# Expert loop: odd passes take their token columns from on-chip activations by a one-hot matmul instead of an indirect gather

A Trainium2 kernel in raw Bass, reviewed for correctness before it was run.

## The reference

~~~python
import math
import jax, jax.numpy as jnp
from jax import lax
import numpy as np
D_MODEL = 1024
BATCH = 1
SEQ = 512
DEPTH = 2
HEAD_DIM = 64
N_TOK_HEADS = 12
TOK_W = N_TOK_HEADS * HEAD_DIM
N_MEM_HEADS = 4
MEM_W = N_MEM_HEADS * HEAD_DIM
MIX_W = TOK_W + MEM_W
N_MEM = 256
Q_BLOCK = 128
DECAY_LORA = 64
AAA_LORA = 64
GATE_LORA = 128
RWKV_SHIFT_W = 3 * TOK_W + DECAY_LORA + AAA_LORA + GATE_LORA
RWKV_IN_W = RWKV_SHIFT_W + MEM_W
FOX_IN_W = 4 * TOK_W + N_TOK_HEADS + MEM_W
N_EXPERTS = 64
TOP_K = 6
D_EXPERT = 256
D_SHARED = 256
ROUTED_SCALE = 2.5
EXPERT_BLOCK = 128
N_FOX_LAYERS = (DEPTH + 1) // 2
N_RWKV_LAYERS = DEPTH // 2
DEEPNORM_ALPHA = (2 * DEPTH) ** 0.25
DEEPNORM_BETA = (8 * DEPTH) ** -0.25
LN_EPS = 1e-5
GN_EPS = 64e-5
kernel_name = 'hybrid_fox_rwkv7_memxattn_moe_deepnorm'
def layer_norm(x, g, b):
    xf = x.astype(jnp.float32)
    mu = jnp.mean(xf, axis=-1, keepdims=True)
    var = jnp.mean(jnp.square(xf - mu), axis=-1, keepdims=True)
    return ((xf - mu) * lax.rsqrt(var + LN_EPS) * g + b).astype(x.dtype)
def token_shift(h):
    return jnp.pad(h[:, :-1], ((0, 0), (1, 0), (0, 0)))
def split_heads(t, n_heads):
    return t.reshape(t.shape[0], t.shape[1], n_heads, HEAD_DIM)
def memory_cross_attention(q_mem, k_mem, v_mem):
    B_, S_, _ = q_mem.shape
    q = split_heads(q_mem, N_MEM_HEADS)
    s = jnp.einsum('bshd,bmhd->bhsm', q, k_mem).astype(jnp.float32) * (HEAD_DIM ** -0.5)
    p = jax.nn.softmax(s, axis=-1).astype(v_mem.dtype)
    return jnp.einsum('bhsm,bmhd->bshd', p, v_mem).reshape(B_, S_, MEM_W)
def forgetting_attention(q, k, v, c):
    cT = jnp.swapaxes(c, 1, 2)
    scale = HEAD_DIM ** -0.5
    n_blocks = q.shape[1] // Q_BLOCK
    outs = []
    for blk in range(n_blocks):
        q0 = blk * Q_BLOCK
        q1 = q0 + Q_BLOCK
        s = jnp.einsum('bqhd,bkhd->bhqk', q[:, q0:q1], k[:, :q1]).astype(jnp.float32) * scale
        s = s + cT[:, :, q0:q1, None] - cT[:, :, None, :q1]
        causal = jnp.arange(q1)[None, :] <= jnp.arange(q0, q1)[:, None]
        s = jnp.where(causal, s, -jnp.inf)
        p = jax.nn.softmax(s, axis=-1).astype(v.dtype)
        outs.append(jnp.einsum('bhqk,bkhd->bqhd', p, v[:, :q1]))
    return jnp.concatenate(outs, axis=1)
def fox_mix(x, w_in, b_f):
    h = x @ w_in
    q, k, v, og, fl, q_mem = jnp.split(
        h, [TOK_W, 2 * TOK_W, 3 * TOK_W, 4 * TOK_W, 4 * TOK_W + N_TOK_HEADS], axis=-1)
    log_f = jax.nn.log_sigmoid((fl + b_f).astype(jnp.float32))
    c = jnp.cumsum(log_f, axis=1)
    o = forgetting_attention(split_heads(q, N_TOK_HEADS), split_heads(k, N_TOK_HEADS),
                             split_heads(v, N_TOK_HEADS), c)
    tok = o.reshape(x.shape[0], x.shape[1], TOK_W) * jax.nn.sigmoid(og)
    return tok.astype(x.dtype), q_mem
def wkv7_scan(r, w, k, v, a, b):
    B_, S_, H_, N_ = r.shape
    def step(state, inp):
        r_t, w_t, k_t, v_t, a_t, b_t = inp
        sa = jnp.einsum('bhij,bhj->bhi', state, a_t)
        state = (state * w_t[:, :, None, :] + sa[..., None] * b_t[:, :, None, :]
                 + v_t[..., None] * k_t[:, :, None, :])
        return state, jnp.einsum('bhij,bhj->bhi', state, r_t)
    xs = tuple(jnp.moveaxis(t, 1, 0) for t in (r, w, k, v, a, b))
    state0 = jnp.zeros((B_, H_, N_, N_), jnp.float32)
    _, y = lax.scan(step, state0, xs)
    return jnp.moveaxis(y, 0, 1)
def rwkv7_mix(x, w_in, mu, w0, w2, a0, a2, g2, k_k, k_a, r_k, lnx_g, lnx_b):
    B_, S_, _ = x.shape
    h = x @ w_in
    hs = h[..., :RWKV_SHIFT_W].astype(jnp.float32)
    hs = hs + mu * (token_shift(hs) - hs)
    r, k, v, wd, ad, gd = jnp.split(
        hs, [TOK_W, 2 * TOK_W, 3 * TOK_W, 3 * TOK_W + DECAY_LORA, 3 * TOK_W + DECAY_LORA + AAA_LORA], axis=-1)
    q_mem = h[..., RWKV_SHIFT_W:]
    w = -jax.nn.softplus(-(w0 + jnp.tanh(wd) @ w2)) - 0.5
    decay = jnp.exp(-jnp.exp(w))
    a = jax.nn.sigmoid(a0 + ad @ a2)
    g = jax.nn.sigmoid(gd) @ g2
    kk = split_heads(k * k_k, N_TOK_HEADS)
    kk = kk / jnp.maximum(jnp.sqrt(jnp.sum(kk * kk, axis=-1, keepdims=True)), 1e-12)
    k = k * (1.0 + (a - 1.0) * k_a)
    rh = split_heads(r, N_TOK_HEADS)
    kh = split_heads(k, N_TOK_HEADS)
    vh = split_heads(v, N_TOK_HEADS)
    ah = split_heads(a, N_TOK_HEADS)
    y = wkv7_scan(rh, split_heads(decay, N_TOK_HEADS), kh, vh, -kk, kk * ah)
    m = jnp.mean(y, axis=-1, keepdims=True)
    var = jnp.mean(jnp.square(y - m), axis=-1, keepdims=True)
    y = ((y - m) * lax.rsqrt(var + GN_EPS)).reshape(B_, S_, TOK_W) * lnx_g + lnx_b
    y = split_heads(y, N_TOK_HEADS) + jnp.sum(rh * kh * r_k, axis=-1, keepdims=True) * vh
    tok = y.reshape(B_, S_, TOK_W) * g
    return tok.astype(x.dtype), q_mem
def moe_ffn(x2, w_router, router_bias, w_gate, w_up, w_down, w_sh_gate, w_sh_up, w_sh_down):
    T = x2.shape[0]
    TK = T * TOP_K
    scores = jax.nn.sigmoid((x2 @ w_router).astype(jnp.float32))
    _, idx = lax.top_k(scores + router_bias.astype(jnp.float32), TOP_K)
    gate = jnp.take_along_axis(scores, idx, axis=1)
    gate = gate / jnp.sum(gate, axis=-1, keepdims=True) * ROUTED_SCALE
    e = idx.reshape(-1)
    tok = jnp.arange(TK, dtype=jnp.int32) // TOP_K
    gflat = gate.reshape(-1)
    counts = jnp.bincount(e, length=N_EXPERTS)
    padded = (counts + EXPERT_BLOCK - 1) // EXPERT_BLOCK * EXPERT_BLOCK
    ends = jnp.cumsum(padded)
    starts = ends - padded
    order = jnp.argsort(e)
    e_sorted = e[order]
    rank = jnp.arange(TK, dtype=jnp.int32) - (jnp.cumsum(counts) - counts)[e_sorted]
    dest = starts[e_sorted] + rank
    n_slots = TK + N_EXPERTS * EXPERT_BLOCK
    n_blocks = n_slots // EXPERT_BLOCK
    slot_tok = jnp.full((n_slots,), T, jnp.int32).at[dest].set(tok[order])
    slot_gate = jnp.zeros((n_slots,), jnp.float32).at[dest].set(gflat[order])
    block_exp = jnp.minimum(
        jnp.searchsorted(ends, jnp.arange(n_blocks, dtype=ends.dtype) * EXPERT_BLOCK, side='right'),
        N_EXPERTS - 1)
    x_pad = jnp.concatenate([x2, jnp.zeros((1, x2.shape[1]), x2.dtype)], axis=0)
    def body(acc, blk):
        tok_b, gate_b, eb = blk
        xb = x_pad[tok_b]
        hb = jax.nn.silu(xb @ w_gate[eb]) * (xb @ w_up[eb])
        yb = hb @ w_down[eb]
        return acc.at[tok_b].add((yb * gate_b[:, None]).astype(acc.dtype)), None
    acc, _ = lax.scan(body, jnp.zeros((T + 1, x2.shape[1]), x2.dtype),
                      (slot_tok.reshape(n_blocks, EXPERT_BLOCK),
                       slot_gate.reshape(n_blocks, EXPERT_BLOCK), block_exp))
    shared = (jax.nn.silu(x2 @ w_sh_gate) * (x2 @ w_sh_up)) @ w_sh_down
    return acc[:T] + shared
def setup_inputs(seed: int = 0) -> dict:
    key = jax.random.key(seed)
    ks = jax.random.split(key, 32)
    n = lambda k, shape: jax.random.normal(k, shape, jnp.float32)
    D = D_MODEL
    NF, NR = N_FOX_LAYERS, N_RWKV_LAYERS
    return {
        'x': n(ks[0], (BATCH, SEQ, D)),
        'mem': n(ks[1], (BATCH, N_MEM, D)),
        'mem_ln_g': 1.0 + 0.02 * n(ks[2], (D,)),
        'mem_ln_b': 0.02 * n(ks[3], (D,)),
        'w_mem_kv': n(ks[4], (D, 2 * MEM_W)) * D ** -0.5,
        'fox_w_in': n(ks[5], (NF, D, FOX_IN_W)) * D ** -0.5,
        'fox_b_f': 2.0 + 0.5 * n(ks[6], (NF, N_TOK_HEADS)),
        'rwkv_w_in': n(ks[7], (NR, D, RWKV_IN_W)) * D ** -0.5,
        'rwkv_mu': jax.random.uniform(ks[8], (NR, RWKV_SHIFT_W), jnp.float32),
        'rwkv_w0': -2.0 + 1.5 * n(ks[9], (NR, TOK_W)),
        'rwkv_w2': n(ks[10], (NR, DECAY_LORA, TOK_W)) * 0.5 * DECAY_LORA ** -0.5,
        'rwkv_a0': 0.5 * n(ks[11], (NR, TOK_W)),
        'rwkv_a2': n(ks[12], (NR, AAA_LORA, TOK_W)) * 0.5 * AAA_LORA ** -0.5,
        'rwkv_g2': n(ks[13], (NR, GATE_LORA, TOK_W)) * GATE_LORA ** -0.5,
        'rwkv_k_k': 1.0 + 0.1 * n(ks[14], (NR, TOK_W)),
        'rwkv_k_a': 1.0 + 0.1 * n(ks[15], (NR, TOK_W)),
        'rwkv_r_k': 0.1 * n(ks[16], (NR, N_TOK_HEADS, HEAD_DIM)),
        'rwkv_lnx_g': 1.0 + 0.02 * n(ks[17], (NR, TOK_W)),
        'rwkv_lnx_b': 0.02 * n(ks[18], (NR, TOK_W)),
        'w_out': n(ks[19], (DEPTH, MIX_W, D)) * MIX_W ** -0.5 * DEEPNORM_BETA,
        'ln1_g': 1.0 + 0.02 * n(ks[20], (DEPTH, D)),
        'ln1_b': 0.02 * n(ks[21], (DEPTH, D)),
        'w_router': n(ks[22], (DEPTH, D, N_EXPERTS)) * D ** -0.5,
        'router_bias': 0.01 * n(ks[23], (DEPTH, N_EXPERTS)),
        'w_exp_gate': n(ks[24], (DEPTH, N_EXPERTS, D, D_EXPERT)) * D ** -0.5,
        'w_exp_up': n(ks[25], (DEPTH, N_EXPERTS, D, D_EXPERT)) * D ** -0.5,
        'w_exp_down': n(ks[26], (DEPTH, N_EXPERTS, D_EXPERT, D)) * D_EXPERT ** -0.5 * DEEPNORM_BETA,
        'w_sh_gate': n(ks[27], (DEPTH, D, D_SHARED)) * D ** -0.5,
        'w_sh_up': n(ks[28], (DEPTH, D, D_SHARED)) * D ** -0.5,
        'w_sh_down': n(ks[29], (DEPTH, D_SHARED, D)) * D_SHARED ** -0.5 * DEEPNORM_BETA,
        'ln2_g': 1.0 + 0.02 * n(ks[30], (DEPTH, D)),
        'ln2_b': 0.02 * n(ks[31], (DEPTH, D)),
    }
def reference(x, mem, mem_ln_g, mem_ln_b, w_mem_kv, fox_w_in, fox_b_f, rwkv_w_in, rwkv_mu,
              rwkv_w0, rwkv_w2, rwkv_a0, rwkv_a2, rwkv_g2, rwkv_k_k, rwkv_k_a, rwkv_r_k,
              rwkv_lnx_g, rwkv_lnx_b, w_out, ln1_g, ln1_b, w_router, router_bias,
              w_exp_gate, w_exp_up, w_exp_down, w_sh_gate, w_sh_up, w_sh_down, ln2_g, ln2_b):
    B_, S_, D = x.shape
    kv = layer_norm(mem, mem_ln_g, mem_ln_b) @ w_mem_kv
    k_mem = split_heads(kv[..., :MEM_W], N_MEM_HEADS)
    v_mem = split_heads(kv[..., MEM_W:], N_MEM_HEADS)
    for i in range(DEPTH):
        j = i // 2
        if i % 2 == 0:
            tok, q_mem = fox_mix(x, fox_w_in[j], fox_b_f[j])
        else:
            tok, q_mem = rwkv7_mix(x, rwkv_w_in[j], rwkv_mu[j], rwkv_w0[j], rwkv_w2[j], rwkv_a0[j],
                                   rwkv_a2[j], rwkv_g2[j], rwkv_k_k[j], rwkv_k_a[j], rwkv_r_k[j],
                                   rwkv_lnx_g[j], rwkv_lnx_b[j])
        mem_out = memory_cross_attention(q_mem, k_mem, v_mem)
        mixed = jnp.concatenate([tok, mem_out.astype(tok.dtype)], axis=-1) @ w_out[i]
        x = layer_norm(DEEPNORM_ALPHA * x + mixed, ln1_g[i], ln1_b[i])
        ffn = moe_ffn(x.reshape(B_ * S_, D), w_router[i], router_bias[i], w_exp_gate[i], w_exp_up[i],
                      w_exp_down[i], w_sh_gate[i], w_sh_up[i], w_sh_down[i]).reshape(B_, S_, D)
        x = layer_norm(DEEPNORM_ALPHA * x + ffn, ln2_g[i], ln2_b[i])
    return x
_drawn_inputs = setup_inputs
def setup_inputs(seed=0):
    import zlib
    import numpy as np
    out = dict(_drawn_inputs(seed))
    spreads = {}
    factors = {'mem_ln_g': 5.24,
     'rwkv_w2': 3.202,
     'rwkv_k_k': 2.849,
     'rwkv_lnx_g': 4.712,
     'rwkv_lnx_b': 4.843}
    for name, (base, spread) in spreads.items():
        noise = np.random.default_rng([zlib.crc32(name.encode()), seed]).standard_normal(out[name].shape)
        drawn = base * np.exp(spread * noise) if base else spread * noise
        out[name] = __import__('jax').numpy.asarray(drawn.astype(out[name].dtype))
    for name, factor in factors.items():
        out[name] = (out[name] * factor).astype(out[name].dtype)
    return out
~~~

## The kernel before

This version passed the check below.

Parts that the change does not touch are left out, as marked.

~~~python
from contextlib import ExitStack
import numpy as np
import concourse.bass as bass
from concourse import mybir
F32, BF16, I32, U32 = mybir.dt.float32, mybir.dt.bfloat16, mybir.dt.int32, mybir.dt.uint32
ALU, ACT, AX = mybir.AluOpType, mybir.ActivationFunctionType, mybir.AxisListType
P = 128
D = 1024
T = 512
NT = T // P
KD = D // P
DEPTH = 2
HD = 64
NH = 12
NMH = 4
TOKW = NH * HD
MEMW = NMH * HD
NMEM = 256
E = 64
TOPK = 6
FE = 256
SLOTS = 64
PAIRS = E // 2
EXTRA = T // SLOTS - 1
MAX_PASSES = PAIRS + T * TOPK // SLOTS
NOBODY = 4096
PASS_STEPS = 2
BY_VECTOR = 3
BY_TENSOR = TOPK - BY_VECTOR
FIXED = 4
SORTED_PAIRS = PAIRS - FIXED // 2
ROUNDS = 5
ROUTED_SCALE = 2.5
ALPHA = (2 * DEPTH) ** 0.25
LN_EPS = 1e-5
BW = 32
BLOCKS = P // BW
GN_EPS = 64e-5
class Names:
    pass
class Chain:
    def __init__(self, eng, sem, start=0):
        self.eng, self.sem, self.n = eng, sem, start
    def inc(self, ins):
        ins.then_inc(self.sem, 1)
        self.n = self.n + 1
        return ins
    def __call__(self, ins):
        self.inc(ins)
        self.eng.wait_ge(self.sem, self.n)
class Phase(ExitStack):
# ... lines 52 to 54 left out
    def sem(self, name):
        self.sems.append(self.nc.alloc_semaphore(name=name))
# ... lines 57 to 65 left out
def constants(K, scope):
    nc = K.nc
    def sb(name, shape, dt=F32):
        return scope.enter_context(nc.sbuf_tensor(name, shape, dt))
# ... lines 70 to 92 left out
    K.gates = sb("gates", [P, NT, TOPK])
    K.plan_pair = sb("plan_pair", [1, MAX_PASSES + 4], I32)
    K.plan_level = sb("plan_level", [1, MAX_PASSES + 4], I32)
    K.plan_slot = sb("plan_slot", [1, MAX_PASSES + 4], I32)
    K.plan_end = sb("plan_end", [1, PAIRS], I32)
    K.plan_turns = sb("plan_turns", [1, 1], I32)
    K.plan_expert = sb("plan_expert", [1, E], I32)
    scratch = sb("iota_scratch", [P, T], I32)
    K.constants_made = scope.enter_context(nc.semaphore("constants_made"))
    def make(pool):
# ... lines 103 to 157 left out
class SharedDown:
    def __init__(self, K, L):
        self.room = scope = ExitStack()
        self.hidden = scope.enter_context(K.nc.sbuf_tensor(f"sh_h{L}", [P, 2, T], F32, side="right"))
        self.w = scope.enter_context(K.nc.sbuf_tensor(f"w_shd{L}", [P, 2, D], F32, side="right"))
        self.src = K.in_["w_sh_down"][L].rearrange("(j p) d -> p j d", p=P)
        self.loaded = scope.enter_context(K.nc.semaphore(f"w_shd{L}_loaded"))
    def load(self, eng):
        eng.dma_start(self.w[:], self.src).then_inc(self.loaded, 16)
def routed_experts_tables(K, L, shared):
    nc, X, XT, ident = K.nc, K.X, K.XT, K.ident
    B = K.banks
    with Phase(nc) as scope:
        def sb(name, shape, dt=F32):
            return scope.enter_context(nc.sbuf_tensor(f"{name}{L}", shape, dt))
# ... lines 173 to 182 left out
        top_f = sb("top_f", [P, NT, 8])
        hot = sb("hot", [P, NT * TOPK, E])
        hot_w = sb("hot_w", [P, NT * TOPK, E])
        mask = sb("mask", [P, NT, E])
# ... lines 187 to 220 left out
        with nc.Block() as block:
            @block.sync
            def _(sp):
# ... lines 224 to 227 left out
                shared.load(sp)
                sp.dma_start(K.x_rows.rearrange("(t p) d -> p t d", p=P), X[:]).then_inc(stored, 16)
                for i in range(2):
                    for m in range(3):
# ... lines 232 to 235 left out
            def _(pe):
                for k in range(KD):
                    if k >= 4:
                        pe.wait_ge(xt_a if k % 2 == 0 else xt_d, (k - 4) // 2 + 1)
                    for t in range(NT):
                        last = pe.transpose(B[k % 4][:, t * P:(t + 1) * P], K.Xk[:, t, k, :], ident[:])
                    last.then_inc(turned, 1)
                pe.wait_ge(loaded, 32)
# ... lines 244 to 296 left out
            def _(dve):
# ... lines 298 to 311 left out
                step(dve.tensor_copy(top_f[:], top_at[:]))
                hot4 = hot[:].rearrange("p (t j) e -> p t j e", t=NT)
                hotw4 = hot_w[:].rearrange("p (t j) e -> p t j e", t=NT)
                for t in range(NT):
# ... lines 316 to 360 left out
                step(dve.tensor_scalar_add(K.rank[:, :, 0:E], K.rank[:, :, 0:E], -1.0))
                cnt = B[5][:, NT * E:(NT + 1) * E].rearrange("p (i a) -> p i a", a=2)
                step(dve.tensor_reduce(most[:, :, 0], cnt, AX.X, ALU.max))
                step(dve.tensor_tensor(over[:], most[:].to_broadcast([P, PAIRS, EXTRA]), K.levels[:].unsqueeze(1).to_broadcast([P, PAIRS, EXTRA]), ALU.is_gt))
                step(dve.tensor_reduce(n_extra[:], over[:], AX.X, ALU.add))
                step(dve.tensor_scalar_add(n_extra[:], n_extra[:], 1.0))
                step(dve.tensor_tensor_scan(end[:], n_extra[:], n_extra[:], 0.0, ALU.add, ALU.bypass))
                step(dve.tensor_scalar(turn[:], K.iota_s[:, 0:MAX_PASSES].rearrange("p (k u) -> p k u", u=2)[:, :, 0],
                                       end[:, PAIRS - 1:PAIRS], None, ALU.is_lt))
                step(dve.tensor_reduce(gsum[:, 0, :], turn[:], AX.X, ALU.add))
                step.inc(dve.tensor_copy(K.plan_turns[:], gsum[0:1, 0, :]))
                step(dve.scalar_tensor_tensor(gsum[:, 1, :], gsum[:, 0, :], 2.0, end[:, PAIRS - 1:PAIRS], ALU.mult, ALU.subtract))
                step(dve.tensor_scalar(end[:, 1:PAIRS], end[:, 1:PAIRS], gsum[:, 1, :], None, ALU.add))
                step.inc(dve.tensor_copy(K.plan_end[:], end[0:1, :]))
                number = K.slot_cols[:, 0, 0, 0:1]
                step(dve.tensor_tensor(ended[:], end[:, 0:PAIRS - 1], number.to_broadcast([P, PAIRS - 1]), ALU.is_le))
                step(dve.tensor_reduce(plan[:, 0:1], ended[:], AX.X, ALU.add))
                step(dve.tensor_reduce(evens[:], ended[:, 0:PAIRS - 1:2], AX.X, ALU.add))
                step(dve.scalar_tensor_tensor(plan[:, 1:2], evens[:], 2.0, plan[:, 0:1], ALU.mult, ALU.subtract))
                step(dve.tensor_tensor(ended[:], ended[:], end[:, 0:PAIRS - 1], ALU.mult))
                step(dve.tensor_reduce(plan[:, 2:3], ended[:], AX.X, ALU.max))
                step(dve.tensor_tensor(plan[:, 2:3], number, plan[:, 2:3], ALU.subtract))
                dve.tensor_scalar_min(plan[:, 2:3], plan[:, 2:3], float(EXTRA)).then_inc(planned, 1)
                shared_hidden(0)
                dve.wait_ge(plan_turned, 1)
                for q, table in enumerate((K.plan_pair, K.plan_slot, K.plan_level)):
                    step.inc(dve.tensor_copy(table[:], B[4][0:1, q * P:q * P + MAX_PASSES + 4]))
                shared_hidden(1)
def load_expert(K, sp, L, e, slot, a, m):
    name = ("w_exp_gate", "w_exp_up", "w_exp_down")[m]
    src = K.in_[name].rearrange("l e r c -> (l e) r c")[bass.ds(L * E + e, 1)]
    src = src.rearrange("e (p k) f -> p (e k f)", p=P)
    sp.dma_start(K.W[:, slot, a, m, :], src).then_inc(K.w_gu[slot] if m < 2 else K.w_dn[slot], 16)
def expert_loop(K, L, shared, out=None, next_weights=None):
    nc, B, ident = K.nc, K.banks, K.ident
    with Phase(nc) as scope:
        def sb(name, shape, dt=F32):
            return scope.enter_context(nc.sbuf_tensor(f"{name}{L}", shape, dt))
        def sem(name):
            return scope.sem(f"experts{L}_{name}")
        xt_room = K.XT[:].rearrange("p k t -> p (k t)")
        onehot = [sb(f"onehot{s}", [P, NT, 2, SLOTS], BF16) for s in range(2)]
        tok_f = [sb(f"tok_f{s}", [P, 1]) for s in range(2)]
        tok = [sb(f"tok{s}", [P, 1], I32) for s in range(2)]
        ahead = [sb(f"ahead{s}", [P, 3], I32) for s in range(2)]
        row = [sb(f"row{s}", [P, 1], I32) for s in range(2)]
        xg = [xt_room[:, s * D:(s + 1) * D] for s in range(2)]
        xt = [xt_room[:, (2 + s) * D:(3 + s) * D].rearrange("p (k t) -> p k t", k=KD) for s in range(2)]
        y = [sb(f"y{s}", [P, D]) for s in range(2)]
        sig, gu, h = sb("sig", [P, FE]), sb("gu", [P, FE]), sb("h", [P, FE])
        ht = sb("ht", [P, 2, P])
        ending = Combination(K, L, scope, shared, out, next_weights)
        slots = B[4][:, 0:4]
        gate, up = B[2][:, 0:FE], B[7][:, 0:FE]
        cleared = sem("cleared")
        onehot_made, slots_made, index_made = sem("onehot_made"), sem("slots_made"), sem("index_made")
        gathered = [sem("gathered0"), sem("gathered1")]
        x_turned, xt_a, xt_d = sem("x_turned"), sem("xt_a"), sem("xt_d")
        gate_done, gate_up_done, sigmoid_done, hidden_done = sem("gate_done"), sem("gate_up_done"), sem("sigmoid_done"), sem("hidden_done")
        h_turned, ht_kept, down_done = sem("h_turned"), sem("ht_kept"), sem("down_done")
        y_a, y_d = sem("y_a"), sem("y_d")
        stored = [sem("stored0"), sem("stored1")]
        steps = sem("steps")
        def entry(eng, table, n, most):
            return eng.value_load(table[0:1, bass.ds(n, 1)] if not isinstance(n, int) else table[0:1, n:n + 1],
                                  min_val=0, max_val=most)
        def through(n, s):
            return 8 * (n - s) + 16
        def held(eng, value):
            return value if isinstance(value, int) else eng.to_reg(value)
        def loop(eng, body):
            for u in range(2):
                body(u, u)
            turns = eng.value_load(K.plan_turns[0:1, 0:1], min_val=PAIRS // 2, max_val=MAX_PASSES // 2)
            with eng.Fori(1, turns) as turn:
                for u in range(2):
                    body(turn * 2 + u, u)
        def one_hot(dve, s, n):
            pair, level = entry(dve, K.plan_pair, n, PAIRS - 1), entry(dve, K.plan_level, n, EXTRA)
            for t in range(NT):
                last = dve.tensor_tensor(
                    onehot[s][:, t], K.rank[:, t, bass.ds(pair * 2, 2)].unsqueeze(2).to_broadcast([P, 2, SLOTS]),
                    K.iota_s[:, bass.ds(level * SLOTS, SLOTS)].unsqueeze(1).to_broadcast([P, 2, SLOTS]), ALU.is_equal)
            last.then_inc(onehot_made, 1)
        def slot_rows(pe, s, n):
            pair = entry(pe, K.plan_pair, n, PAIRS - 1)
            wait_from(pe, index_made, n)
            pe.wait_ge(onehot_made, n + 1)
            for t in range(NT):
                last = pe.matmul(slots, onehot[s][:, t].rearrange("p a s -> p (a s)"),
                                 K.slot_cols[:, t, bass.ds(pair, 1), :].rearrange("p i c -> p (i c)"),
                                 start=(t == 0), stop=(t == NT - 1))
            last.then_inc(slots_made, 1)
        def index_rows(dve, s, dst, n, step):
            dve.wait_ge(slots_made, n + 1)
            wait_from(dve, gathered[s], through(n - 2, s))
            step(dve.tensor_scalar(tok_f[s][:], slots[:, 0:1], float(NOBODY), slots[:, 1:2], ALU.add, ALU.add))
            dve.tensor_copy(tok[s][:], tok_f[s][:])
            for a in range(2):
                half = slice(64 * a, 64 * a + 64)
                last = dve.tensor_tensor(dst[half, :], slots[half, 2 + a:3 + a], tok_f[s][half, :], ALU.add)
            last.then_inc(index_made, 1)
        def gather(pool, s, n):
            value = held(pool, n + 1)
            pool.wait_ge(cleared, 1)
            pool.wait_ge(index_made, value)
            pool.indirect_dma_start(out=xg[s], out_offset=None, in_=K.x_rows,
                                    in_offset=bass.IndirectOffsetOnAxis(ap=tok[s][:], axis=0),
                                    bounds_check=T - 1, oob_is_err=False).then_inc(gathered[s], 16)
        def turn_x(pe, s, n):
            pe.wait_ge(gathered[s], through(n, s))
            xk = xg[s].rearrange("p (q k) -> p k q", k=KD)
            for k in range(KD):
                ins = pe.transpose(B[k // 4][:, (k % 4) * P:(k % 4 + 1) * P], xk[:, k, :], ident[:])
                if k % 4 == 3:
                    ins.then_inc(x_turned, 1)
        def keep_xt(eng, s, n, half):
            eng.wait_ge(x_turned, 2 * n + 1 + half)
            dst = xt_room[:, (2 + s) * D + half * 512:(2 + s) * D + half * 512 + 512]
            if half == 0:
                eng.activation(dst, B[0][:], ACT.Copy).then_inc(xt_a, 1)
            else:
                eng.tensor_copy(dst, B[1][:]).then_inc(xt_d, 1)
        def gate_up(pe, s, n, pair, w):
            pe.wait_ge(K.w_gu[w], pair * 32 + (K.w_gu_base + 64 - 32 * w))
            pe.wait_ge(xt_a, n + 1)
            pe.wait_ge(xt_d, n + 1)
            wait_from(pe, hidden_done, n)
            for m, done in ((0, gate_done), (1, gate_up_done)):
                for k in range(KD):
                    for a in range(2):
                        last = pe.matmul((gate, up)[m][64 * a:64 * a + 64, :], xt[s][:, k, 64 * a:64 * a + 64],
                                         K.W[:, w, a, m, k * FE:(k + 1) * FE], start=(k == 0), stop=(k == KD - 1))
                last.then_inc(done, 1)
        def sigmoid(act, n):
            wait_from(act, hidden_done, n)
            act.wait_ge(gate_done, n + 1)
            act.activation(sig[:], gate, ACT.Sigmoid).then_inc(sigmoid_done, 1)
        def hidden(dve, n, step):
            dve.wait_ge(sigmoid_done, n + 1)
            step(dve.tensor_tensor(gu[:], sig[:], gate, ALU.mult))
            dve.wait_ge(gate_up_done, n + 1)
            dve.tensor_tensor(h[:], gu[:], up, ALU.mult).then_inc(hidden_done, 1)
        def turn_h(pe, n):
            pe.wait_ge(hidden_done, n + 1)
            hk = h[:].rearrange("p (q j) -> p j q", j=2)
            for j in range(2):
                last = pe.transpose(B[3][:, j * P:(j + 1) * P], hk[:, j, :], ident[:])
            last.then_inc(h_turned, 1)
        def keep_ht(dve, n):
            dve.wait_ge(h_turned, n + 1)
            dve.tensor_copy(ht[:].rearrange("p j t -> p (j t)"), B[3][:, 0:2 * P]).then_inc(ht_kept, 1)
        def down(pe, n, pair, w):
            pe.wait_ge(K.w_dn[w], pair * 16 + (K.w_dn_base + 32 - 16 * w))
            pe.wait_ge(ht_kept, n + 1)
# ... lines 516 to 522 left out
                                         K.W[:, w, a, 2, at:at + 512], start=(j == 0), stop=(j == 1))
                last.then_inc(down_done, 1)
        def keep_y(eng, s, n, half):
            wait_from(eng, stored[s], through(n - 2, s))
            eng.wait_ge(down_done, 2 * n + 1 + half)
            dst = y[s][:, half * 512:half * 512 + 512]
            if half == 0:
                eng.activation(dst, B[5][:], ACT.Copy).then_inc(y_a, 1)
            else:
                eng.tensor_copy(dst, B[6][:]).then_inc(y_d, 1)
        def scatter(pool, s, n):
            value = held(pool, n + 1)
            pool.wait_ge(cleared, 1)
            pool.wait_ge(y_a, value)
            pool.wait_ge(y_d, value)
            pool.indirect_dma_start(out=K.y_rows, out_offset=bass.IndirectOffsetOnAxis(ap=row[s][:], axis=0),
                                    in_=y[s][:], in_offset=None,
                                    bounds_check=TOPK * T - 1, oob_is_err=False).then_inc(stored[s], 16)
        with nc.Block() as block:
            @block.sync
            def _(sp):
                def refill(i, slot):
                    passes = sp.value_load(K.plan_end[0:1, bass.ds(i, 1)], min_val=1, max_val=MAX_PASSES)
                    experts = [sp.value_load(K.plan_expert[0:1, bass.ds(2 * i + 4 + a, 1)], min_val=0, max_val=E - 1) for a in range(2)]
                    used, used2 = held(sp, passes), held(sp, passes * 2)
                    sp.wait_ge(gate_done, 1)
                    sp.wait_ge(gate_done, used)
                    for a in range(2):
                        load_expert(K, sp, L, experts[a], slot, a, 0)
                    sp.wait_ge(gate_up_done, 1)
                    sp.wait_ge(gate_up_done, used)
                    for a in range(2):
                        load_expert(K, sp, L, experts[a], slot, a, 1)
                    sp.wait_ge(down_done, 2)
                    sp.wait_ge(down_done, used2)
                    for a in range(2):
                        load_expert(K, sp, L, experts[a], slot, a, 2)
                with sp.Fori(0, PAIRS // 2 - 1) as turn:
                    for u in range(2):
                        refill(turn * 2 + u, u)
                ending.load(sp)
            @block.gpsimd
            def _(pool):
                pool.memset(xg[0], 0.0)
                pool.memset(xg[1], 0.0).then_inc(cleared, 1)
                pool.wait_ge(cleared, 1)
                gather(pool, 0, 0)
                gather(pool, 1, 1)
                def one_pass(n, u):
                    read = held(pool, 2 * (n + 1))
                    pool.wait_ge(cleared, 1)
                    pool.wait_ge(x_turned, read)
                    gather(pool, u, n + 2)
                    scatter(pool, u, n)
                loop(pool, one_pass)
                turns = pool.value_load(K.plan_turns[0:1, 0:1], min_val=PAIRS // 2, max_val=MAX_PASSES // 2)
                all_stored, all_gathered = held(pool, turns * 16), held(pool, turns * 16 + 16)
                for s in range(2):
                    pool.wait_ge(cleared, 1)
                    pool.wait_ge(stored[s], all_stored)
                    pool.wait_ge(gathered[s], all_gathered)
                pool.memset(tok_f[0][:], 0.0).then_inc(ending.y_stored, 1)
            @block.tensor
            def _(pe):
                for n in range(3):
                    slot_rows(pe, n % 2, n)
                turn_x(pe, 0, 0)
                def one_pass(n, u):
                    pair, slot = entry(pe, K.plan_pair, n, PAIRS - 1), entry(pe, K.plan_slot, n, 1)
                    def from_slot(w):
                        gate_up(pe, u, n, pair, w)
                        turn_x(pe, 1 - u, n + 1)
                        turn_h(pe, n)
                        slot_rows(pe, 1 - u, n + 3)
                        down(pe, n, pair, w)
                    with pe.If(slot > 0):
                        from_slot(1)
                    with pe.Else():
                        from_slot(0)
                loop(pe, one_pass)
                ending.products(pe)
            @block.scalar
            def _(act):
                keep_xt(act, 0, 0, 0)
                def one_pass(n, u):
                    sigmoid(act, n)
                    keep_xt(act, 1 - u, n + 1, 0)
                    keep_y(act, u, n, 0)
                loop(act, one_pass)
                ending.scale(act)
            @block.vector
            def _(dve):
                step = Chain(dve, steps)
                one_hot(dve, 0, 0)
                one_hot(dve, 1, 1)
                for n in range(3):
                    index_rows(dve, n % 2, ahead[1][:, n:n + 1], n, step)
                    if n < 2:
                        one_hot(dve, n % 2, n + 2)
                keep_xt(dve, 0, 0, 1)
                start = step.n
                def one_pass(n, u):
                    step = Chain(dve, steps, start + n * PASS_STEPS)
                    hidden(dve, n, step)
                    keep_xt(dve, 1 - u, n + 1, 1)
                    keep_ht(dve, n)
                    wait_from(dve, stored[u], through(n - 2, u))
                    dve.wait_ge(index_made, n + 3)
                    dve.tensor_copy(row[u][:], ahead[1 - u][:, 0:1])
                    dve.tensor_copy(ahead[u][:, 0:2], ahead[1 - u][:, 1:3])
                    index_rows(dve, 1 - u, ahead[u][:, 2:3], n + 3, step)
                    one_hot(dve, u, n + 4)
                    keep_y(dve, u, n, 1)
                loop(dve, one_pass)
                ending.sums(dve)
    shared.room.close()
class Combination:
    def __init__(self, K, L, scope, shared, out, next_weights):
        def sb(name, shape):
            return scope.enter_context(K.nc.sbuf_tensor(f"{name}{L}", shape, F32))
        def sem(name):
            return scope.sem(f"combine{L}_{name}")
        self.K, self.shared, self.out, self.next_weights = K, shared, out, next_weights
        self.rows = K.arena.rearrange("p (t j d) -> p t j d", t=NT, j=TOPK)
        self.y = K.y_rows.rearrange("(j t p) d -> t p j d", j=TOPK, p=P)
        self.diagonal = sb("diagonal", [P, NT, BY_TENSOR, P])
        self.loaded_v = [sem(f"rows_v{t}") for t in range(NT)]
        self.loaded_t = [sem(f"rows_t{t}") for t in range(NT)]
        self.added, self.diagonals, self.summed, self.scaled, self.y_stored = (
            sem(n) for n in ("added", "diagonals", "summed", "scaled", "y_stored"))
        self.ln = LayerNorm(K, scope, f"ln2_{L}", K.in_["ln2_g"][L:L + 1, :], K.in_["ln2_b"][L:L + 1, :])
        self.tiles = TileTurner(K, scope, f"combine_tiles{L}", K.banks) if out is None else None
    def load(self, sp):
        K, ln = self.K, self.ln
        ln.load(sp)
        if self.next_weights is not None:
            self.next_weights.begin(sp)
        sp.wait_ge(self.y_stored, 1)
        for t in range(NT):
            sp.dma_start(self.rows[:, t, 0:BY_VECTOR], self.y[t][:, 0:BY_VECTOR]).then_inc(self.loaded_v[t], 16)
            sp.dma_start(self.rows[:, t, BY_VECTOR:TOPK], self.y[t][:, BY_VECTOR:TOPK]).then_inc(self.loaded_t[t], 16)
        if self.out is not None:
            for t in range(NT):
                sp.wait_ge(ln.done, 2 * (t + 1))
                sp.dma_start(self.out[0, t * P:(t + 1) * P, :], K.X[:, t, :]).then_inc(K.out_stored, 16)
            sp.wait_ge(K.out_stored, 16 * NT)
    def products(self, pe):
        B, shared = self.K.banks, self.shared
        pe.wait_ge(self.scaled, 1)
        pe.wait_ge(self.diagonals, 1)
        pe.wait_ge(shared.loaded, 16)
        for t in range(NT):
            for half in range(2):
                for j in range(2):
                    pe.matmul(B[2 * t + half][:], shared.hidden[:, j, t * P:(t + 1) * P], shared.w[:, j, half * 512:(half + 1) * 512],
                              start=(j == 0), stop=False)
        pe.wait_ge(self.diagonals, NT * BY_TENSOR)
        for t in range(NT):
            pe.wait_ge(self.loaded_t[t], 16)
            for half in range(2):
                for j in range(BY_TENSOR):
                    last = pe.matmul(B[2 * t + half][:], self.diagonal[:, t, j, :],
                                     self.rows[:, t, BY_VECTOR + j, half * 512:(half + 1) * 512],
                                     start=False, stop=(j == BY_TENSOR - 1))
                last.then_inc(self.summed, 1)
            if self.tiles is not None and t:
# ... lines 689 to 691 left out
    def sums(self, dve):
        K, X, B = self.K, self.K.X, self.K.banks
# ... lines 694 to 710 left out
    def scale(self, act):
        K = self.K
# ... lines 713 to 722 left out
class LayerNorm:
    def __init__(self, K, scope, name, g, b):
        nc = K.nc
        self.src = (g, b)
        self.g = scope.enter_context(nc.sbuf_tensor(f"{name}_g", [P, D], F32))
        self.b = scope.enter_context(nc.sbuf_tensor(f"{name}_b", [P, D], F32))
        self.stats = scope.enter_context(nc.sbuf_tensor(f"{name}_stats", [P, 2, 6], F32))
        self.mv = scope.enter_context(nc.sbuf_tensor(f"{name}_mv", [P, 2], F32))
        self.rstd = scope.enter_context(nc.sbuf_tensor(f"{name}_rstd", [P, 1], F32))
# ... lines 732 to 739 left out
    def normalize(self, dve, x, t):
# ... lines 741 to 746 left out
        step(dve.reciprocal(self.rstd[:], self.rstd[:]))
        ins = dve.tensor_scalar(x, x, self.mv[:, 0:1], self.rstd[:], ALU.subtract, ALU.mult)
        ins.then_inc(self.normal, 1)
        dve.wait_ge(self.normal, t + 1)
        if t == 0:
# ... lines 752 to 758 left out
class TileTurner:
# ... lines 760 to 764 left out
    def turn(self, pe, ln, t):
        pe.wait_ge(ln.done, 2 * t + 2)
        for half in range(2):
            bank = self.banks[2 * t + half]
            for q in range(4):
                last = pe.transpose(bank[:, q * P:(q + 1) * P], self.K.Xk[:, t, 4 * half + q, :], self.K.ident[:])
            last.then_inc(self.turned, 1)
    def parts(self, t, half):
# ... lines 773 to 805 left out
WC = 256
def fox_layer(K, L, j, make_constants):
# ... lines 808 to 814 left out
    HK = HD + 1
# ... lines 816 to 822 left out
    NM = NMEM // P
    M = room[:, 0:NM * D].rearrange("p (t d) -> p t d", t=NM)
    MT = room[:, NM * D:NM * D + KD * NMEM].rearrange("p (k t) -> p k t", k=KD)
    w_in = K.in_["fox_w_in"][j].rearrange("(p k) n -> p k n", k=KD)
    with Phase(nc) as scope:
        def sb(name, shape, dt=F32):
            return scope.enter_context(nc.sbuf_tensor(name, shape, dt))
        def sem(name):
            return scope.sem(f"foxin_{name}")
        NB = 4
# ... lines 833 to 852 left out
        MEM_AT = 8
        with nc.Block() as block:
# ... lines 855 to 976 left out
            def _(dve):
# ... lines 978 to 980 left out
                for t in range(NM):
                    ln.normalize(dve, M[:, t, :], t)
                for n in keep(dve, 1, False, kept_d):
                    if n == MEM_AT:
                        mem_turner.copy_odd(dve)
# ... lines 986 to 994 left out
                    if n == 6:
                        dve.wait_ge(c_made, 1)
                        dve.tensor_scalar_mul(cT[:], B[1][0:NH, :], -1.0).then_inc(c_kept, 1)
    pairs = [("tok", i) for i in range(NH // 2)] + [("mem", i) for i in range(NMH // 2)]
    with ExitStack() as scope:
        w_out = OutWeights(K, scope, L)
        attention(K, L, pairs, dict(qT=qT, kT=kT, v=v, sgT=sgT, qmT=qmT, probT=probT), w_out)
        output_projection(K, L, w_out)
class BlockSolver:
# ... lines 1004 to 1008 left out
    def take_room(self, scope):
        def sb(n, size):
            return scope.enter_context(self.K.nc.sbuf_tensor(f"solver_{n}{self.name}", [self.rows, size], F32, side="right"))
# ... lines 1012 to 1058 left out
def attention(K, L, pairs, d, w_out, solvers=None, bases=None, first_chunk=None):
    nc, B = K.nc, K.banks
    with Phase(nc) as scope:
        def sb(nm, shape, dt=F32):
            return scope.enter_context(nc.sbuf_tensor(f"att{L}_{nm}", shape, dt))
# ... lines 1064 to 1066 left out
        N, NP, PER = len(units), len(pairs), 2 * NT
        BUFS, AHEAD = 4, 3
        blocks = max(NT if kind == "tok" else NMEM // P for kind, i in pairs)
        prob = [sb(f"prob{s}", [P, blocks * P]) for s in range(BUFS)]
        probT = [d["probT"] if s == 0 and "probT" in d else sb(f"probT{s}", [P, 2, blocks, T])[:] for s in range(2)]
# ... lines 1072 to 1077 left out
        def n_blocks(n):
            j, t, e = units[n]
            return t + 1 if pairs[j][0] == "tok" else NMEM // P
        def pair_blocks(j):
            return NT if pairs[j][0] == "tok" else NMEM // P
        with nc.Block() as block:
            @block.sync
# ... lines 1085 to 1100 left out
            def _(pe):
                def scores(n):
# ... lines 1103 to 1107 left out
                    bank = B[n % 3]
                    if kind == "tok":
                        pe.matmul(bank[:, 0:w], d["qT"][:, h, t * P:(t + 1) * P], d["kT"][:, h, 0:w],
                                  start=True, stop=False, skip_group_check=True)
                        last = pe.matmul(bank[:, t * P:(t + 1) * P], K.ident16[:], K.causal[:], start=False, stop=True, skip_group_check=True)
                    else:
                        last = pe.matmul(bank[:, 0:w], d["qmT"][:, h, t * P:(t + 1) * P], K.k_memT[:, h, :], start=True, stop=True)
# ... lines 1115 to 1122 left out
                def weigh(j, b):
                    kind, i = pairs[j]
                    if b == 0:
                        pe.wait_ge(kept, PER * (j + 1))
                        if j >= 2:
                            pe.wait_ge(out, j - 1)
                    val = d["v"] if kind == "tok" else K.v_mem
                    q0 = b * P if kind == "tok" else 0
                    for e in range(2):
                        h = 2 * i + e
# ... lines 1133 to 1172 left out
            def _(dve):
                step = Chain(dve, steps)
                def leave(j):
                    kind, i = pairs[j]
                    dve.wait_ge(weighed, j + 1)
                    o = B[6 + j % 2][:]
                    if kind == "tok":
                        dve.tensor_tensor(K.XT[:, i, :], o, d["sgT"][:, i, :], ALU.mult).then_inc(out, 1)
                    else:
# ... lines 1182 to 1210 left out
class OutWeights:
    def __init__(self, K, scope, L):
        self.src = K.in_["w_out"][L].rearrange("(k p) n -> p k n", p=P)
        self.tile = scope.enter_context(K.nc.sbuf_tensor(f"w_out{L}", [P, KD, D], F32))
        self.loaded = scope.enter_context(K.nc.semaphore(f"w_out{L}_loaded"))
        self.row_loaded = [scope.enter_context(K.nc.semaphore(f"w_out{L}_row{k}_loaded")) for k in range(KD)]
    def load(self, eng):
        eng.dma_start(self.tile[:], self.src).then_inc(self.loaded, 16)
    def load_by_rows(self, eng):
        for k in range(KD):
            eng.dma_start(self.tile[:, k, :], self.src[:, k, :]).then_inc(self.row_loaded[k], 16)
def output_projection(K, L, w_out, by_rows=False):
    nc, B, X = K.nc, K.banks, K.X
    with Phase(nc) as scope:
# ... lines 1225 to 1270 left out
TILES = TOKW // P
N_VEC = 20 + 5 * TILES
WBUFS = 2
IN_ORDER = (9, 0, 3, 6, 1, 4, 7, 2, 5, 8, 10)
MU, W0, A0, KK, KA, RK = 0, 20, 26, 32, 38, 44
GROUPS, GH = 3, 4
def rwkv_layer(K, L, j, finish_last):
# ... lines 1278 to 1285 left out
    R = Names()
# ... lines 1287 to 1300 left out
    with ExitStack() as outer:
        def sbo(name, shape, dt=F32):
            return outer.enter_context(nc.sbuf_tensor(f"rwkv_{name}", shape, dt))
# ... lines 1304 to 1309 left out
        with Phase(nc) as scope:
            def sb(name, shape, dt=F32):
                return scope.enter_context(nc.sbuf_tensor(f"rwkv_{name}", shape, dt))
# ... lines 1313 to 1330 left out
class RwkvWeights:
    def __init__(self, K, scope, R, j, g2):
        def sb(name, shape):
            return scope.enter_context(K.nc.sbuf_tensor(f"rin_{name}", shape, F32))
# ... lines 1335 to 1356 left out
def rwkv_inputs(K, R, j, weights, qmT, solvers):
    nc, B = K.nc, K.banks
    with Phase(nc) as scope:
        def sb(name, shape, dt=F32):
            return scope.enter_context(nc.sbuf_tensor(f"rin_{name}", shape, dt))
# ... lines 1362 to 1382 left out
        AR = R.AR.rearrange("p (i c) (x t) -> p i c x t", i=TILES, x=2)
# ... lines 1384 to 1632 left out
def rwkv_chunks(K, R, j, g2, bases, attend):
    nc, B = K.nc, K.banks
    with Phase(nc) as scope:
        def sb(name, shape, dt=F32):
            return scope.enter_context(nc.sbuf_tensor(f"rck_{name}", shape, dt))
        def sem(name):
            return scope.sem(f"rck_{name}")
        W = [R.W[:, s * NH:(s + 1) * NH, :] for s in range(2)]
        Tm, Xm, QT6 = R.Tm, R.Xm, R.QT6
        QT5 = sb("QT5", [P, NH, P])
        A = sb("A", [P, NH, 3 * P])
# ... lines 1644 to 1657 left out
        BR, KA_, KR = slice(0, P), slice(P, 2 * P), slice(2 * P, 3 * P)
        EVEN, ODD, STATE = 5, 6, 7
        OUT = (3, 4)
# ... lines 1661 to 1758 left out
        Z, U = sb("Z", [P, NH, HD]), sb("U", [P, NH, HD])
        S = [sb(f"S{s}", [P, TILES, HD]) for s in range(2)]
# ... lines 1761 to 1769 left out
        with nc.Block() as block:
# ... lines 1771 to 1808 left out
            def _(pe):
# ... lines 1810 to 1839 left out
                def z(c):
# ... lines 1841 to 1844 left out
                    for h in range(NH):
                        i, p = heads(h)
                        last = pe.matmul(slot(h), A[:, h, KA_], R.V[:, c, h * HD:(h + 1) * HD], start=True, stop=(c == 0))
                        if c:
                            last = pe.matmul(slot(h), ARv[p, i, c, 0:P], S[c % 2][p, i, :], start=False, stop=True)
                    last.then_inc(z_made, 1)
                def u(c):
# ... lines 1852 to 2091 left out
def shared_state(nc, scope, ins):
    def sb(name, shape, dt=F32):
        return scope.enter_context(nc.sbuf_tensor(name, shape, dt))
    def sem(name):
        return scope.enter_context(nc.semaphore(name))
    K = Names()
    K.nc, K.in_ = nc, ins
    K.banks = [scope.enter_context(nc.psum_tensor(f"bank{i}", [P, 512], F32)) for i in range(8)]
    K.X = sb("X", [P, NT, D])
    K.XT = sb("XT", [P, KD, T])
    K.Xk = K.X[:].rearrange("p t (q k) -> p t k q", k=KD)
    K.W = sb("W", [P, 2, 2, 3, KD * FE])
    K.arena = K.W[:].rearrange("p a b c d -> p (a b c d)")
    K.k_memT = sb("k_memT", [HD, NMH, NMEM])
    K.v_mem = sb("v_mem", [P, NMEM // P, MEMW])
    K.x_rows = nc.dram_tensor("x_rows", [T, D], F32).ap()
    K.y_rows = nc.dram_tensor("y_rows", [TOPK * T, D], F32).ap()
    K.blocks_in = nc.dram_tensor("blocks_in", [NH, NT, BLOCKS, BW, BW], F32).ap()
    K.blocks_out = nc.dram_tensor("blocks_out", [NT, BLOCKS, BW, NH, BW], F32).ap()
# ... lines 2111 to 2115 left out
def decoder_trunk(nc, ins, out):
    with ExitStack() as scope:
        K = shared_state(nc, scope, ins)
# ... lines 2119 to 2128 left out
_INS = ["x", "mem", "mem_ln_g", "mem_ln_b", "w_mem_kv", "fox_w_in", "fox_b_f", "rwkv_w_in", "rwkv_mu", "rwkv_w0",
# ... lines 2130 to 2132 left out
def kernel(**inputs):
# ... lines 2134 to 2136 left out
    from concourse.bass_utils import run_bass_kernel_spmd as _run
    nc = _bacc.Bacc("TRN2", target_bir_lowering=False, num_devices=1)
    arrays, aps = {}, {}
    for name in _INS:
        a = _np.ascontiguousarray(inputs[name])
        arrays[f"in_{name}_dram"] = a
        aps[name] = nc.dram_tensor(f"in_{name}_dram", a.shape, _mybir.dt.from_np(a.dtype), kind="ExternalInput").ap()
    out = nc.dram_tensor("out_dram", (1, T, D), F32, kind="ExternalOutput").ap()
# ... lines 2145 to 2148 left out
~~~

## The change

The expert loop fetched each pass's 128 token rows from `K.x_rows` with an indirect DMA and transposed them on TensorE. The change keeps that path for even passes. For odd passes it multiplies the resident `K.Xk` by the pass's one-hot matrix, which selects and transposes in one step into the same two banks. This halves the number of gathers on the GpSimd queue, leaves one gather buffer, index tile and semaphore, and adds an fp32 copy of the one-hot (`hot`) with its own semaphore.

~~~diff
--- before.py
+++ after.py
@@ -400,22 +400,23 @@
             return scope.sem(f"experts{L}_{name}")
         xt_room = K.XT[:].rearrange("p k t -> p (k t)")
         onehot = [sb(f"onehot{s}", [P, NT, 2, SLOTS], BF16) for s in range(2)]
         tok_f = [sb(f"tok_f{s}", [P, 1]) for s in range(2)]
-        tok = [sb(f"tok{s}", [P, 1], I32) for s in range(2)]
+        tok = sb("tok", [P, 1], I32)
         ahead = [sb(f"ahead{s}", [P, 3], I32) for s in range(2)]
         row = [sb(f"row{s}", [P, 1], I32) for s in range(2)]
-        xg = [xt_room[:, s * D:(s + 1) * D] for s in range(2)]
+        xg = xt_room[:, 0:D]
         xt = [xt_room[:, (2 + s) * D:(3 + s) * D].rearrange("p (k t) -> p k t", k=KD) for s in range(2)]
         y = [sb(f"y{s}", [P, D]) for s in range(2)]
         sig, gu, h = sb("sig", [P, FE]), sb("gu", [P, FE]), sb("h", [P, FE])
         ht = sb("ht", [P, 2, P])
+        hot = sb("hot_rows", [P, NT, P])
         ending = Combination(K, L, scope, shared, out, next_weights)
         slots = B[4][:, 0:4]
         gate, up = B[2][:, 0:FE], B[7][:, 0:FE]
         cleared = sem("cleared")
         onehot_made, slots_made, index_made = sem("onehot_made"), sem("slots_made"), sem("index_made")
-        gathered = [sem("gathered0"), sem("gathered1")]
+        gathered, hot_made = sem("gathered"), sem("hot_made")
         x_turned, xt_a, xt_d = sem("x_turned"), sem("xt_a"), sem("xt_d")
         gate_done, gate_up_done, sigmoid_done, hidden_done = sem("gate_done"), sem("gate_up_done"), sem("sigmoid_done"), sem("hidden_done")
         h_turned, ht_kept, down_done = sem("h_turned"), sem("ht_kept"), sem("down_done")
         y_a, y_d = sem("y_a"), sem("y_d")
@@ -452,25 +453,40 @@
                                  start=(t == 0), stop=(t == NT - 1))
             last.then_inc(slots_made, 1)
         def index_rows(dve, s, dst, n, step):
             dve.wait_ge(slots_made, n + 1)
-            wait_from(dve, gathered[s], through(n - 2, s))
+            if s == 0:
+                wait_from(dve, gathered, through(n - 2, s))
             step(dve.tensor_scalar(tok_f[s][:], slots[:, 0:1], float(NOBODY), slots[:, 1:2], ALU.add, ALU.add))
-            dve.tensor_copy(tok[s][:], tok_f[s][:])
+            if s == 0:
+                dve.tensor_copy(tok[:], tok_f[s][:])
             for a in range(2):
                 half = slice(64 * a, 64 * a + 64)
                 last = dve.tensor_tensor(dst[half, :], slots[half, 2 + a:3 + a], tok_f[s][half, :], ALU.add)
             last.then_inc(index_made, 1)
-        def gather(pool, s, n):
+        def gather(pool, n):
             value = held(pool, n + 1)
             pool.wait_ge(cleared, 1)
             pool.wait_ge(index_made, value)
-            pool.indirect_dma_start(out=xg[s], out_offset=None, in_=K.x_rows,
-                                    in_offset=bass.IndirectOffsetOnAxis(ap=tok[s][:], axis=0),
-                                    bounds_check=T - 1, oob_is_err=False).then_inc(gathered[s], 16)
+            pool.indirect_dma_start(out=xg, out_offset=None, in_=K.x_rows,
+                                    in_offset=bass.IndirectOffsetOnAxis(ap=tok[:], axis=0),
+                                    bounds_check=T - 1, oob_is_err=False).then_inc(gathered, 16)
+        def keep_hot(dve, n):
+            dve.wait_ge(onehot_made, n + 1)
+            dve.tensor_copy(hot[:], onehot[1][:].rearrange("p t a s -> p t (a s)")).then_inc(hot_made, 2)
+        def pick_x(pe, n):
+            pe.wait_ge(hot_made, n + 1)
+            for k in range(KD):
+                for t in range(NT):
+                    ins = pe.matmul(B[k // 4][:, (k % 4) * P:(k % 4 + 1) * P], K.Xk[:, t, k, :], hot[:, t, :],
+                                    start=(t == 0), stop=(t == NT - 1))
+                if k % 4 == 3:
+                    ins.then_inc(x_turned, 1)
         def turn_x(pe, s, n):
-            pe.wait_ge(gathered[s], through(n, s))
-            xk = xg[s].rearrange("p (q k) -> p k q", k=KD)
+            if s:
+                return pick_x(pe, n)
+            pe.wait_ge(gathered, through(n, s))
+            xk = xg.rearrange("p (q k) -> p k q", k=KD)
             for k in range(KD):
                 ins = pe.transpose(B[k // 4][:, (k % 4) * P:(k % 4 + 1) * P], xk[:, k, :], ident[:])
                 if k % 4 == 3:
                     ins.then_inc(x_turned, 1)
@@ -562,26 +578,25 @@
                         refill(turn * 2 + u, u)
                 ending.load(sp)
             @block.gpsimd
             def _(pool):
-                pool.memset(xg[0], 0.0)
-                pool.memset(xg[1], 0.0).then_inc(cleared, 1)
+                pool.memset(xg, 0.0).then_inc(cleared, 1)
                 pool.wait_ge(cleared, 1)
-                gather(pool, 0, 0)
-                gather(pool, 1, 1)
+                gather(pool, 0)
                 def one_pass(n, u):
-                    read = held(pool, 2 * (n + 1))
-                    pool.wait_ge(cleared, 1)
-                    pool.wait_ge(x_turned, read)
-                    gather(pool, u, n + 2)
+                    if u == 0:
+                        read = held(pool, 2 * (n + 1))
+                        pool.wait_ge(cleared, 1)
+                        pool.wait_ge(x_turned, read)
+                        gather(pool, n + 2)
                     scatter(pool, u, n)
                 loop(pool, one_pass)
                 turns = pool.value_load(K.plan_turns[0:1, 0:1], min_val=PAIRS // 2, max_val=MAX_PASSES // 2)
                 all_stored, all_gathered = held(pool, turns * 16), held(pool, turns * 16 + 16)
                 for s in range(2):
                     pool.wait_ge(cleared, 1)
                     pool.wait_ge(stored[s], all_stored)
-                    pool.wait_ge(gathered[s], all_gathered)
+                pool.wait_ge(gathered, all_gathered)
                 pool.memset(tok_f[0][:], 0.0).then_inc(ending.y_stored, 1)
             @block.tensor
             def _(pe):
                 for n in range(3):
@@ -616,8 +631,10 @@
                 one_hot(dve, 0, 0)
                 one_hot(dve, 1, 1)
                 for n in range(3):
                     index_rows(dve, n % 2, ahead[1][:, n:n + 1], n, step)
+                    if n == 1:
+                        keep_hot(dve, 1)
                     if n < 2:
                         one_hot(dve, n % 2, n + 2)
                 keep_xt(dve, 0, 0, 1)
                 start = step.n
@@ -625,8 +642,10 @@
                     step = Chain(dve, steps, start + n * PASS_STEPS)
                     hidden(dve, n, step)
                     keep_xt(dve, 1 - u, n + 1, 1)
                     keep_ht(dve, n)
+                    if u == 0:
+                        keep_hot(dve, n + 3)
                     wait_from(dve, stored[u], through(n - 2, u))
                     dve.wait_ge(index_made, n + 3)
                     dve.tensor_copy(row[u][:], ahead[1 - u][:, 0:1])
                     dve.tensor_copy(ahead[u][:, 0:2], ahead[1 - u][:, 1:3])
~~~

## The check

The check is the build for the chip, then a run in the instruction-level simulator with its race detector on. The run must end, and the outputs must be finite and agree with the reference within bounds. The ways it can end:

A. it passes
B. a data race: two accesses to the same memory (SBUF, PSUM or DRAM) that nothing orders, a PSUM bank conflict among them
C. a semaphore race: a wait that different increments can meet, or an increment or clear that is not ordered with a wait and can change what the wait sees
D. deadlock or hang: instructions wait on each other for ever, whether the build finds the cycle, the simulator stops, or the run times out
E. NaN or inf turns up in an output or on the way
F. wrong values: finite, but they differ from the reference by more than the check allows
G. a read of memory that was never written or still holds another tile's data, or an access out of bounds
H. the build refuses the kernel: no space, an operand or instruction that the hardware rules do not allow, or a check of the builder such as low-precision accumulation
I. the chip stops the program with an error

## The review, before the run

**Layout of the new product.** `K.Xk[:, t, k, :]` is [tokens, q] and `hot[:, t, :]` is [tokens, slot], so the sum over `t` gives [q, slot]. The old transpose of `xk[:, k, :]` gave the same shape. Slot order `(a s)` matches `slot_rows` and the `64 * a` column slices in `gate_up`. Both operands are fp32. Empty slots become zero columns; their row index stays at `NOBODY` or above, beyond the scatter's bound, so they are dropped as before.

**PSUM.** The four column groups of a bank run one after another, each with `start=(t == 0)` and `stop=(t == NT - 1)`. A later start clears only written-bits, not finished data. Banks 0 and 1 are free because `gate_up` waits for `xt_a` and `xt_d` to reach n+1 before `turn_x` for n+1. `x_turned` still rises by two per pass.

**`hot`, read after write.** `keep_hot(dve, 1)` brings `hot_made` to 2, and `keep_hot(dve, n + 3)` in pass 0 brings it to 4. `pick_x` for pass 1 needs 2 and for pass 3 needs 4. In general an odd m needs m+1, which is exactly what its own copy supplies.

**`hot`, write after read.** In even pass n, DVE first runs `keep_xt(dve, 1 - u, n + 1, 1)`. That waits for `x_turned` at 2n+4, the last matmul of `pick_x(n + 1)`. Only then is `hot` rewritten.

**Source of the copy.** In even pass n, `onehot[1]` holds pass n+3, written by `one_hot(dve, 1, n + 3)` in pass n-1 or in the prologue. `onehot_made` is n+4 there, which is the value `keep_hot` waits for. It is overwritten in pass n+1, after several `step` waits.

**Prologue.** `keep_hot(dve, 1)` reads `onehot[1]`, and `one_hot(dve, 1, 3)` then writes it on the same engine with no semaphore between. This is write-after-read on an in-order engine. The Trainium skill's VectorE page reports stale same-engine data for read-after-write, not for this direction. It is safe by order unless the detector wants a semaphore here as well.

**`tok` and `xg`.** Even `index_rows(n)` waits `through(n - 2, 0)` = 8n. For n=2 that is 16 (gather 0 done), for n=4 it is 32. Gather n+2 waits for `x_turned` at 2(n+1), after PE has read `xg`, and for `index_made` at n+3. Gathers are therefore serial on the single semaphore.

**Final counts.** One gather before the loop and one per turn make 16·turns+16, equal to `all_gathered`. PE's last wait, `through(2·turns, 0)`, is the same number. Each `stored[s]` still reaches 16·turns.

**`tok_f` and `row`.** `tok_f[1]` now has only DVE readers, and two passes of `index_made` waits separate its uses. `row[u]` is still published by `y_d`. The closing pool `memset` of `tok_f[0]` follows the last `keep_y` through `stored`.

**`K.X`.** It must stay unscaled through the loop. The visible code calls `ending.sums(dve)` after DVE's loop. DVE's last `keep_xt` waits on a turn that PE issues after the last `pick_x`, so no write to X can overtake a read.

**Deadlock.** `pick_x(n + 1)` in pass n needs a copy DVE made in pass n-2 or the prologue. The odd index no longer waits on a gather. Pool's odd pass only scatters. No cycle appears.

**Build.** `hot_rows` adds 2 KiB per partition while the 4 KiB freed from the old `xg[1]` stays idle inside `K.XT`. Visible allocations at layer 0 are large, and the next layer's weights may be live too, so space cannot be closed from the lines shown. `then_inc(hot_made, 2)` is the only visible compute increment above one. The semaphore count is unchanged.

**Numerics.** An fp32 product with exact ones and zeros should match the gathered rows to fp32 matmul accuracy, which the kernel already relies on elsewhere.

**Least trusted.** The SBUF room for `hot_rows` and the increment of two deserve the least trust, then the prologue's same-engine overwrite of `onehot[1]`.

A 71%, B 8%, C 2%, D 3%, E 1%, F 4%, G 1%, H 9%, I 1%

Forecast: A

## The result

The version failed with a data race.

~~~text
RaceCondition: Single-core race (core 0)
WRITE(onehot10) without proper synchronization with prior op READ(onehot10) which is DVE instruction #389, but this WRITE is only synchronized with DVE instructions through #386.
Prior Instruction I-4687 : DVE TensorCopy out=[dt.float32@hot_rows0_set:[[512, 128], [1, 512]]] in=[dt.bfloat16@onehot10_set:[[512, 128], [1, 512]]]  update:S[experts0_hot_made]+=2
Current Instruction I-4706 : DVE TensorTensor out=[dt.bfloat16@onehot10_set:[[512, 128], [1, 128]]] in=[dt.float32@rank_set:R[DVE_tmp_4711][[256, 128], [1, 2], [0, 64]], dt.float32@iota_s_set:R[DVE_tmp_4717][[512, 128], [0, 2], [1, 64]]] op=AluOpType.is_equal 
~~~

## The repair

A later version passed the same check. Against the failing version:

~~~diff
--- before.py
+++ after.py
@@ -432,18 +432,20 @@
         def loop(eng, body):
             for u in range(2):
                 body(u, u)
             turns = eng.value_load(K.plan_turns[0:1, 0:1], min_val=PAIRS // 2, max_val=MAX_PASSES // 2)
             with eng.Fori(1, turns) as turn:
                 for u in range(2):
                     body(turn * 2 + u, u)
         def one_hot(dve, s, n):
             pair, level = entry(dve, K.plan_pair, n, PAIRS - 1), entry(dve, K.plan_level, n, EXTRA)
+            if s:
+                wait_from(dve, hot_made, n - 1)
             for t in range(NT):
                 last = dve.tensor_tensor(
                     onehot[s][:, t], K.rank[:, t, bass.ds(pair * 2, 2)].unsqueeze(2).to_broadcast([P, 2, SLOTS]),
                     K.iota_s[:, bass.ds(level * SLOTS, SLOTS)].unsqueeze(1).to_broadcast([P, 2, SLOTS]), ALU.is_equal)
             last.then_inc(onehot_made, 1)
         def slot_rows(pe, s, n):
             pair = entry(pe, K.plan_pair, n, PAIRS - 1)
             wait_from(pe, index_made, n)
             pe.wait_ge(onehot_made, n + 1)
~~~

## Why

**The fault.** Before the change, only TensorE read `onehot[1]`, in `slot_rows`. DVE's wait `dve.wait_ge(slots_made, n + 1)` in `index_rows` ordered that read before the next overwrite. The change adds a second reader, on DVE itself: `dve.tensor_copy(hot[:], onehot[1][:].rearrange("p t a s -> p t (a s)")).then_inc(hot_made, 2)`. In the prologue no wait orders this read before the next write of the same buffer.

**Order of events in the prologue, trip n=1.**

1. `index_rows` for pass 1 issues `step(dve.tensor_scalar(tok_f[s][:], ...))`. The `Chain` then makes DVE wait for that instruction's own increment.
2. With s = 1 the `tok` copy is skipped. Two `tensor_tensor` instructions follow, one per half, with no wait after them.
3. `keep_hot(dve, 1)` waits for `onehot_made` at 2, which an earlier `one_hot` reached. That wait says nothing about the copy. It then issues the copy.
4. `one_hot(dve, 1, 3)` loads two table entries and writes `onehot[1]`. It waits on no semaphore that the copy, or anything after the copy, increments.

This fits the tool's numbers. If the `tensor_scalar` is #386, the two `tensor_tensor` instructions are #387 and #388 and the copy is #389. The message says the write is synchronised with DVE only through #386, and names the copy as #389. The copy carries `update:S[experts0_hot_made]+=2`, and at that point DVE waits for it nowhere. The tying of numbers to lines assumes that waits are not counted. The gap of three fits that assumption.

**Why the loop does not show it.** In an even pass, `keep_hot(dve, n + 3)` is followed by `index_rows`, whose `step` waits for a DVE instruction issued after the copy. The next write of `onehot[1]` comes in the odd pass, after that pass's `step` waits as well. The visible code has the gap only in the prologue.

**The repair.** `if s:` with `wait_from(dve, hot_made, n - 1)` in `one_hot` removes it. The copy for odd pass m raises `hot_made` to m+1. The write for odd pass n must follow the copy for pass n-2, which raises it to n-1.

- For `one_hot(dve, 1, 1)` the value is 0, and there is no earlier copy.
- For `one_hot(dve, 1, 3)` the value is 2, which is exactly the increment of `keep_hot(dve, 1)`.
- In odd pass n the call is for n+4, so the value is n+3. The copy in pass n-1, for pass n+2, supplies it.

Where there is such a copy, it stands earlier in DVE's own code, so the new wait cannot block for ever. Inside the loop it repeats an order that the `step` waits already give. The `if s` is right because `hot` is copied only from `onehot[1]`.

This cures the missing order rather than hiding it: the write now follows the completion of the read. The diff contains no other change, and the later version passed, so this check found nothing else wrong. The body of `wait_from` is in lines left out.

## On a chip

Whether it would do harm on a chip is not settled by anything shown. The Trainium skill's VectorE page (VectorE: DVE Perf Modes) reports stale data for a same-engine read after a write and says that the drain between operations is not a data-visibility fence, but it gives no case of a later instruction's write overtaking an earlier instruction's read. The engine takes its instructions in order, but the same page says that a next instruction which is not held starts before the drain is over, so program order does not prove that the copy's reads end before the overwrite begins.

## The review in hindsight

The review found the exact place. Under "Prologue" it wrote that `keep_hot(dve, 1)` reads `onehot[1]` and `one_hot(dve, 1, 3)` writes it "with no semaphore between", which is the fault. It then closed the point with "It is safe by order unless the detector wants a semaphore here as well", ranked it last among the least trusted places, and gave B 8%.

The step that went wrong replaced the question asked by a hardware question. The check runs a race detector, and the absence of a measured chip failure for write-after-read does not show that the detector accepts program order on one engine.

The review already held the right test. For the loop it closed the same hazard by "several `step` waits". Applied to the prologue, that test means finding a DVE wait, after the copy and before the write, on something the copy or a later DVE instruction increments. There is none: `one_hot` starts with two `entry` loads and goes straight to `tensor_tensor`. The `Chain` class, which makes DVE wait on its own instructions, was a further sign that program order is not taken as enough in this code.

The concerns ranked above it, SBUF room for `hot_rows` and the increment of two, did not matter: the repaired version keeps both and passed.

## What to carry to other kernels

When a change adds a reader to a buffer, find the next write of that buffer on every path, prologue included, and name the wait that puts it after the new read; a wait that covers the old reader need not cover the new one. Do this even if reader and writer sit on the same engine, because this detector refused a DVE write after a DVE read that had only program order between them. Waits that protect a steady loop by accident, such as those of an unrelated chain, can be absent in the peeled start.
